# A change to a kernel

A Trainium2 kernel in raw Bass. Each change is traced through the code before it is run; then its result is given, and at the end why.

## The inputs

From the reference program:

~~~python
D_MODEL = 1024
BATCH = 1
SEQ = 512
DEPTH = 2
DEC_BATCH = 8
DEC_SEQ = 1
PAST_LEN = 4096
PAGE_SIZE = 128
ML_HEADS = 4
ML_DH = 128
ML_W = ML_HEADS * ML_DH
GLA_HEADS = 4
GLA_DK = 64
GLA_DV = 128
GLA_KW = GLA_HEADS * GLA_DK
GLA_VW = GLA_HEADS * GLA_DV
GLA_RANK = 16
GLA_TAU = 16.0
POOL_GROUPS = 4
POOL_GDIM = 128
POOL_W = POOL_GROUPS * POOL_GDIM
POOL_WINDOWS = (2, 4, 8, 16)
POOL_BUF = 15
N_BRANCH = 3
CHUNK = 64
D_FF = 2816
N_EXPERTS = 8
TOP_K = 2
D_FF_EXPERT = 1408
N_DENSE = (DEPTH + 1) // 2
N_MOE = DEPTH // 2
EPS = 1e-6
NEG = -1e30
IN_SPLITS = (ML_W, ML_W, ML_W, ML_HEADS, ML_HEADS, ML_W,
             GLA_KW, GLA_KW, GLA_VW, GLA_RANK, GLA_VW,
             POOL_W, N_BRANCH * D_MODEL)
D_IN = sum(IN_SPLITS)
kernel_name = 'hybrid_mlstm_gla_pool_decoder_step'
~~~

The reference program's inputs, by name, type and shape:

~~~text
x_prompt: float32 [1, 512, 1024]
x_sample: float32 [8, 1, 1024]
state_mlstm_C: float32 [2, 8, 4, 128, 128]
state_mlstm_n: float32 [2, 8, 4, 128]
state_mlstm_m: float32 [2, 8, 4]
state_gla_S: float32 [2, 8, 4, 64, 128]
state_pool_buf: float32 [2, 8, 15, 512]
norm1_g: float32 [2, 1024]
w_in: float32 [2, 1024, 7192]
mlstm_if_bias: float32 [2, 2, 4]
mlstm_norm_g: float32 [2, 512]
gla_gate_w: float32 [2, 16, 256]
gla_gate_b: float32 [2, 256]
gla_norm_g: float32 [2, 512]
pool_w: float32 [2, 4, 128, 128]
pool_scale: float32 [2, 512]
w_branch: float32 [2, 3, 512, 1024]
w_out: float32 [2, 1024, 1024]
norm2_g: float32 [2, 1024]
ffn_wg: float32 [1, 1024, 2816]
ffn_wu: float32 [1, 1024, 2816]
ffn_wd: float32 [1, 2816, 1024]
router_w: float32 [1, 1024, 8]
moe_wg: float32 [1, 8, 1024, 1408]
moe_wu: float32 [1, 8, 1024, 1408]
moe_wd: float32 [1, 8, 1408, 1024]
final_norm_g: float32 [1024]
~~~

## The kernel

This version passes the check below. Parts that the changes do not touch are left out, as marked.

~~~python
from contextlib import ExitStack
import numpy as np
import concourse.bass as bass
from concourse import mybir
F32 = mybir.dt.float32
F32R = mybir.dt.float32r
ALU = mybir.AluOpType
ACT = mybir.ActivationFunctionType
AX = mybir.AxisListType
P = 128
DEPTH = 2
D = 1024
# ... lines 13 to 22 left out
E = 8
NJ = 16
FE_TILES = 1408 // P
CAP = 160
WIDE = 192
REST = CAP - P
PASSES = NJ - 2
SLOTS = (PASSES + 1) * CAP
# ... lines 31 to 44 left out
ROUTER = LAYER1 + S_MIX
MOE0 = ROUTER + 1
N_SLABS = MOE0 + E * S_JOB
# ... lines 48 to 62 left out
C_ID, C_ONE, C_NEG, C_KEEP, C_SEL, C_INV, C_IOTA = 0, 128, 256, 384, 512, 1024, 1088
# ... lines 64 to 69 left out
        self.sem, self.end, n = sem, {}, 0
# ... lines 71 to 74 left out
    def after(self, name, rep=0):
        return rep * self.total + self.end[name]
JOB_PLACE = [i % RAW for i in range(6 * RAW)] + [i % (RAW - 1) for i in range(S_JOB - 6 * RAW)]
def place(n):
    return n % RAW if n < MOE0 else (MOE0 + JOB_PLACE[(n - MOE0) % S_JOB]) % RAW
def arrivals(n, j=0):
    before = sum(place(m) == place(n) for m in range(n + 1))
    a_turn = range(MOE0, MOE0 + S_JOB) if n >= MOE0 else range(FF_TURN)
    return 16 * before + j * (16 * sum(place(m) == place(n) for m in a_turn))
def turn(n):
    return S_JOB if n >= MOE0 else FF_TURN
def down_slab(f):
    return 3 * f + 4 if f < FE_TILES - 1 else S_JOB - 1
def rests(n, j=0):
    return n + 1 + j * (S_JOB if n >= MOE0 else FF_TURN)
# ... lines 90 to 95 left out
def decoder(nc, slabs, x_in, vectors, if_bias, gate_w, pool_w, consts, ml_m0, ml_n0, ml_C0,
# ... lines 97 to 103 left out
    ps = ctx.enter_context(nc.psum_tensor("ps", [P, 8, 512], F32))
# ... lines 105 to 120 left out
    ones = con[:, C_ONE:C_ONE + P]
    neg_mask = con[:, C_NEG:C_NEG + P]
    keep_mask = con[:, C_KEEP:C_KEEP + P]
# ... lines 124 to 165 left out
    S = sb("S", [P, 2, P], where=gla_a)
# ... lines 167 to 236 left out
    yt = sb("yt", [P, 2, D], where=moe)
    hg = sb("hg", [P, KT, 2 * CAP], F32R, where=moe)
# ... lines 239 to 242 left out
    rank = sb("rank", [P, 5, E], where=moe)
    first_at = sb("first_at", [P, 5], where=moe)
    first_root = sb("first_root", [P, 5], where=moe)
    sel_t = sb("sel_t", [P, 5, E], where=moe)
    pick = sb("pick", [P, 2, 5, E], where=moe)
    comb = sb("comb", [P, 5, E], where=moe)
    red = sb("red", [P, 5], where=moe)
# ... lines 250 to 265 left out
    gsum = sb("gsum", [P, CAP], where=moe)
    usum = sb("usum", [P, CAP], where=moe)
    msig = sb("msig", [P, CAP], where=moe)
    ma = sb("ma", [P, 2, CAP], where=moe)
    ma_parts = sb("ma_parts", [P, 2, 2 * CAP], F32R, where=moe)
# ... lines 271 to 283 left out
    gain_diag_ready, gain_row_ps, gain_row_ready = sem("gain_diag"), sem("gain_row_ps"), sem("gain_row")
# ... lines 285 to 290 left out
        sem(n) for n in ("st_S", "st_C", "st_nm", "st_Cs", "st_ns", "st_Ss", "st_pu", "st_y", "st_keep"))
    g = Steps(sem("gla"), loga_pe=1, y=2, abs=2, exp=1, ln=1, loga=1, scan=8, diff=8, clip=1, e=5,
              qk=11, turn=TT, copy=TT, turnk=TT, copyk=TT + 1)
    gc = Steps(sem("gla_chunk"), att=1, mask=1, sin=2, o=1, ocopy=1, su=4, ns=2)
# ... lines 295 to 298 left out
    ml = Steps(sem("mlstm"), turn=1, copies=2, dm=1, exps=7, scol=1, sc01=1, p01=2, sc23=1, p23=2,
               vw=1, out=1, cst=2, absd=1, maxd=1, rec=1,
               scaled=TT, back=1, h=1)
# ... lines 302 to 319 left out
    rt = Steps(sem("routing"), logits=1, turn=1, lt=2, cmp=2, tie=1, rank=1, sum=1, picks=3, mask=1,
               counted=1, pass1=1, pass2=1, pass3=1, ends=1, first=1, base=1, slot=1, prod=1, sumslot=1,
               index=1, past=1, expert=1, tables=3)
    wt = Steps(sem("shares"), norm=1, mx=1, sub=1, exp=1, tot=1, rtot=1, prob=1, mine=1, p2=1, two=1, rtwo=1,
               share=1, masks=6, parts=2, ordered=1)
    h_rows_ready = sem("h_rows_ready")
    x_turned, x_rows_ready, x_rows_by_dve = sem("x_turned"), sem("x_rows_ready"), sem("x_rows_by_dve")
    sqrt_table, root_ready, totals_ready = sem("sqrt_table"), sem("root_ready"), sem("totals_ready")
    first_weighed, first_found, chosen_ready = sem("first_weighed"), sem("first_found"), sem("chosen_ready")
# ... lines 329 to 337 left out
    y_main, tail_table = sem("y_main"), sem("tail_table")
    y_copied, y_added, y_stored, all_stored = (sem(n) for n in ("y_copied", "y_added", "y_stored", "all_stored"))
# ... lines 340 to 355 left out
        at = N_GATES * l + k
# ... lines 357 to 367 left out
        if first_merge <= i < S_BRANCH:
            mp, at = divmod(i - first_merge, 6)
            return slabs[l * LAYER1 + first_merge + 6 * mp + (4, 5, 0, 2, 1, 3)[at]]
        return slabs[n]
    def gate_kept(l, k):
        return gate_stored[k % 2], 16 * (N_GATES // 2 * l + k // 2 + 1)
    def split_whole(n, j=0):
        return lo_ready, rests(n, j)
    def out_ps(o):
        return ps[:, 2 * (o % 2):2 * (o % 2) + 2, 0:HALF]
    def gathered_ps(b):
        return ps[:, 2 * b:2 * b + 2].rearrange("p b (a c) -> p b a c", a=2)[:, :, :, 0:P]
    def hg_part(b, lo):
        return hg[:, 4 * b:4 * b + 4, CAP * lo:CAP * lo + P].rearrange("p (b a) c -> p b a c", a=2)
    def out_sums():
        return ps[:, 6:8, 0:2 * (P + 1)].rearrange("p a (b c) -> p a b c", c=P + 1)[:, :, :, P]
    def gathered_rest():
        return ps[:, 2:4, P:2 * P].rearrange("p a (b c) -> p a b c", c=REST)
    def hg_rest(lo):
        return hg[:, :, CAP * lo + P:CAP * (lo + 1)].rearrange("p (b a) c -> p a b c", a=2)
    def tile_rows(i):
        return P if i < 4 else NS_TOK
    def pair(i):
        return (6, 0, 2, 6, 0)[i]
    def chosen(i):
        return second[0:tile_rows(i), i, 0:CAP]
    def first_gathered_ps(kk):
        return ps[:, (0, 1, 2, 3, 6, 7, 4, 5)[kk], 0:CAP]
    def first_gathered_at(kk):
        return (first_gathered, kk + 1) if kk < KT - 2 else (gathered, kk - KT + 3)
    def first_hi_at(kk):
        return (first_hi, kk + 1) if kk < KT - 3 else (hg_hi_ready, kk - KT + 4)
    def first_lo_at(kk):
        return first_lo if kk < KT - 3 else hg_lo_ready
    def x_rows_at(i):
        return (x_rows_by_dve, 1) if i == 3 else (x_rows_ready, min(i, 3) + 1)
    def tail_pair(i):
        return (6, 2, 4, 0)[i % 4]
    def root_diag(i):
        return gain_row[0:tile_rows(i), P * i:P * i + tile_rows(i)]
    def gain_of(r):
        return vec[:, r // 2, (V_N1, V_N2)[r % 2]:][:, 0:KT]
    def halves(ap):
        return ap.rearrange("p (a b) -> p a b", a=2)
    def mixers_done(l):
        return ((po.sem, po.after("y3", l)), (st_S, 16 * (l + 1)), (st_Ss, 32 * (l + 1)),
                (st_C, 16 * H * (l + 1)), (st_nm, 48 * (l + 1)), (st_Cs, 16 * H * (l + 1)),
                (st_ns, 16 * (l + 1)))
    @block.sync
    def _(sp):
        sp.dma_start(vec[:], vectors).then_inc(vectors_in, 16)
        def load(n):
            if n >= RAW:
                sp.wait_ge(*split_whole(slab_before(n)))
            sp.dma_start(raw[:, place(n)], slab_source(n)).then_inc(arrived[place(n)], 16)
# ... lines 423 to 440 left out
        for n in range(turns_from + FF_TURNS * FF_TURN, MOE0 + RAW):
            load(n)
        sp.wait_ge(rt.sem, rt.after("tables"))
        passes_sp = sp.value_load(jt[:, NJ:NJ + 1], min_val=E, max_val=PASSES)
        with sp.Fori(0, passes_sp) as j:
            own = sp.value_load(jt[:, bass.ds(j, 1)], min_val=0, max_val=(E - 1) * S_JOB)
            after = sp.value_load(jt[:, bass.ds(j + 1, 1)], min_val=0, max_val=(E - 1) * S_JOB)
            for i in range(RAW, S_JOB + RAW):
                n = MOE0 + i
# ... lines 450 to 461 left out
    def _(pool):
# ... lines 463 to 489 left out
        for l in range(DEPTH):
# ... lines 491 to 501 left out
            for j in range(2):
                pool.dma_start(Ss[:, j], gla_S0[l, j]).then_inc(S_in_s[j], 16)
                for half in range(2):
                    own = v_rows[l, 2 * j + half].rearrange("b e -> (b e)").unsqueeze(0)
                    pool.dma_start(vb[64 * half:64 * half + 64, j].rearrange("p b e -> p (b e)"),
                                   own.to_broadcast([64, NS_TOK * P])).then_inc(vb_in[j], 16)
# ... lines 508 to 523 left out
            for h in range(H):
# ... lines 525 to 533 left out
                if h == 2:
                    pool.wait_ge(den_stored, 16 * (l + 1))
                    pool.dma_start(rec_b[:].rearrange("p b h -> p (b h)"),
                                   den_rows[l].to_broadcast([P, NS_TOK * H])).then_inc(rec_in, 16)
# ... lines 538 to 544 left out
            def across(to, a, h, landed):
                own = kq_rows[l, a, h].rearrange("b e -> (b e)").unsqueeze(0)
                pool.dma_start(to[:, h % 2].rearrange("p b e -> p (b e)"),
                               own.to_broadcast([P, NS_TOK * P])).then_inc(landed[h % 2], 16)
# ... lines 549 to 564 left out
                pool.wait_ge(s, n)
            for k in range(N_GATES):
                if k >= GATE_PLACES:
                    before = k - GATE_PLACES
                    if before < 2 * H:
                        pool.wait_ge(gated, 2 * H * l + before + 1)
                    else:
                        pool.wait_ge(*evac(l * O_LAYER1 + branch_out(before)))
                pool.wait_ge(*gate_kept(l, k))
                at, back = gate_back(l, k)
                pool.dma_start(gs[:, at], gates_kept[l, k]).then_inc(back[0], 16)
            if l == 0:
                for k in range(N_GATES - 2, N_GATES):
                    pool.wait_ge(*evac(branch_out(k)))
                nc.gpsimd.memset(zeros[:], 0.0).then_inc(zeros_ready, 1)
                pool.wait_ge(zeros_ready, 1)
                pool.dma_start(slots.rearrange("s d -> (s d)").rearrange("(p n c) -> p n c", p=P, c=ZEROS),
                               zeros[:].unsqueeze(1).to_broadcast([P, 25, ZEROS])).then_inc(
                                   slots_zeroed, 16)
                pool.wait_ge(slots_zeroed, 16)
        def load_rows(first):
            pool.dma_start(rows_in[:], slots[bass.ds(first, P)]).then_inc(rows_loaded, 16)
            for b in range(4):
                pool.dma_start(rest_in[REST * b:REST * (b + 1)],
                               slots[bass.ds(first + P, REST), D // 4 * b:D // 4 * (b + 1)]).then_inc(
# ... lines 590 to 595 stand in the diff
            pool.wait_ge(h_rows_ready, i + 1)
            for k in range(2):
                pool.indirect_dma_start(slots, bass.IndirectOffsetOnAxis(ap=index[rws, k, i:i + 1], axis=0),
                                        first[rws, i], None).then_inc(dispatched, 16)
        pool.wait_ge(dispatched, 160)
        pool.wait_ge(rt.sem, rt.after("tables"))
        last = pool.value_load(jt[:, NJ + 1:NJ + 2], min_val=E - 1, max_val=PASSES - 1)
        def store_y(j, landed):
            pool.wait_ge(y_main, j + 2)
            pool.dma_start(slots[bass.ds(j * CAP, P)], yt[:, 0]).then_inc(landed, 16)
            pool.wait_ge(y_added, j + 2)
            pool.dma_start(slots[bass.ds(j * CAP + P, REST)], yt[0:REST, 1]).then_inc(landed, 16)
        def rows_back(to, k, i, landed):
            rws = slice(0, tile_rows(i))
            pool.indirect_dma_start(to[rws, i], None, slots,
                                    bass.IndirectOffsetOnAxis(ap=order[rws, k, i:i + 1], axis=0)).then_inc(
                                        landed[i], 16)
        with pool.Fori(0, last) as j:
            pool.wait_ge(gathered, j * 2 + 2)
            load_rows(j * CAP + CAP)
            store_y(j, y_stored)
        pool.wait_ge(gathered, last * 2 + 2)
        load_rows(last * CAP + CAP)
        def stored(value, n):
            pool.wait_ge(y_stored, value)
# ... lines 621 to 631 left out
    def _(act):
# ... lines 633 to 648 left out
        def norm(r):
# ... lines 650 to 653 left out
            nc.scalar.activation(rs[:, 0], rs[:, 0], ACT.Exp, scale=-0.5).then_inc(rs_steps, 1)
# ... lines 655 to 668 left out
        def gla(l):
# ... lines 670 to 675 left out
            nc.scalar.activation(dec[:], dec[:], ACT.Exp, scale=-1.0).then_inc(g.sem, 1)
            act.wait_ge(rows.sem, rows.after("abs", l))
            nc.scalar.activation(row_M[:], row_M[:], ACT.Exp, scale=-1.0).then_inc(rows.sem, 1)
# ... lines 679 to 687 left out
            nc.scalar.activation(ge[:, 0], mid, ACT.Exp, scale=1.0 / 16).then_inc(g.sem, 1)
            nc.scalar.activation(ge[:, 1], end, ACT.Exp, scale=1.0 / 16).then_inc(g.sem, 1)
            nc.scalar.activation(ea[:], la[:, :, NP_TOK:T], ACT.Exp, scale=1.0 / 16).then_inc(g.sem, 1)
            act.wait_ge(g.sem, g.after("clip", l) + 3)
            nc.scalar.activation(dec[:, :, 0:NP_TOK], la[:, :, 0:NP_TOK], ACT.Exp,
                                 scale=1.0 / 16).then_inc(g.sem, 1)
            act.wait_ge(g.sem, g.after("clip", l) + 4)
            nc.scalar.activation(la[:, :, 0:NP_TOK], la[:, :, 0:NP_TOK], ACT.Exp,
# ... lines 696 to 707 left out
            for tt in range(TT):
# ... lines 709 to 714 left out
                if tt == 2:
                    act.wait_ge(rows.sem, rows.after("m", l))
                    nc.scalar.activation(row_f[:, 0:NP_TOK], row_b[:, 0:NP_TOK], ACT.Exp,
# ... lines 718 to 721 left out
        def mlstm(l):
            act.wait_ge(rows.sem, rows.after("sdiff", l))
            nc.scalar.activation(w3[:], w3[:], ACT.Exp).then_inc(rows.sem, 1)
            fill(4)
            for h in range(H):
# ... lines 727 to 732 left out
                for tt in range(TT):
                    nc.scalar.activation(wgt[:, tt, token_tile(tt)], dm[:, tt], ACT.Exp,
                                         bias=acol[:, tt, h:h + 1]).then_inc(ml.sem, 1)
                for tt in range(TT - 1):
                    rest = slice((tt + 1) * P, NP_TOK)
                    nc.scalar.activation(wgt[:, tt, rest], ps[:, 6, rest], ACT.Exp,
# ... lines 739 to 762 left out
        def head_norm(l):
# ... lines 764 to 781 left out
            for t in range(0, 8, 2):
                nc.scalar.activation(mixed[:, t:t + 2], mixed[:, t:t + 2], ACT.Exp,
# ... lines 784 to 793 left out
        def gate_sigmoid(l, k):
            at, back = gate_back(l, k)
            act.wait_ge(*back)
# ... lines 797 to 813 left out
        def merge(l, nb, ob):
# ... lines 815 to 828 left out
            for m in range(KT):
# ... lines 830 to 834 left out
                if l == 1 and m == 2:
                    act.wait_ge(gain_row_ps, 1)
                    nc.scalar.activation(gain_row[:].rearrange("p (a d) -> p a d", a=2), ps[:, 6:8],
                                         ACT.Copy).then_inc(gain_row_ready, 1)
# ... lines 839 to 856 left out
                    square(2, m)
                    m += 1
        def gathered_hi(p, b):
            act.wait_ge(gathered, p * 2 + (2 - b))
            nc.scalar.activation(hg_part(b, 0), gathered_ps(b), ACT.Copy).then_inc(hg_hi_ready, 1)
            if b:
                nc.scalar.activation(hg_rest(0), gathered_rest(), ACT.Copy).then_inc(hg_hi_ready, 1)
        def x_rows(i):
            rws = tile_rows(i)
            act.wait_ge(x_turned, i + 1)
            nc.scalar.activation(xt[0:rws, i].rearrange("p (a d) -> p a d", a=2),
                                 ps[0:rws, pair(i):pair(i) + 2], ACT.Copy).then_inc(x_rows_ready, 1)
        def routing():
            split_hi(ROUTER + 2)
            nc.scalar.activation(msig[0:1, 0:1], eps[0:1], ACT.Sqrt).then_inc(sqrt_table, 1)
            act.wait_ge(ssq_ready, 4)
            act.wait_ge(lt_cleared, 1)
            for rws, tiles in ((slice(0, P), slice(0, 4)), (slice(0, NS_TOK), slice(4, 5))):
                nc.scalar.activation(rs_col[rws, tiles], ps[rws, 3, tiles], ACT.Sqrt,
                                     bias=eps[rws], scale=1.0 / D).then_inc(rs_col_steps, 1)
            for i in (0, 1, 2, 4):
                x_rows(i)
            split_hi(MOE0 + 2)
            for kk in range(KT):
# ... lines 881 to 888 stand in the diff
            for f in range(FE_TILES):
                if f > 1:
                    split_hi(s0 + gate_slab(f) + 2, j)
                elif f == 0:
                    act.wait_ge(sqrt_table, 1)
                    nc.scalar.activation(msig[0:1, 0:1], eps[0:1], ACT.Sigmoid).then_inc(table_loaded, 1)
                    split_hi(s0 + gate_slab(f) + 3, j)
                act.wait_ge(m_sum, f0 + (f + 1))
                if f == 0:
                    act.wait_ge(table_loaded, j + 1)
                nc.scalar.activation(msig[:], gsum[:], ACT.Sigmoid).then_inc(m_sig, 1)
                if f > 1:
                    split_hi(s0 + gate_slab(f) + 3, j)
                if f == 0:
                    split_hi(s0 + down_slab(0), j)
                elif f < last:
                    split_hi(s0 + down_slab(f - 1) + 2, j)
                act.wait_ge(m_act, f0 + (f + 1))
                nc.scalar.activation(ma_parts[:, f % 2, 0:CAP], ma[:, f % 2], ACT.Copy).then_inc(m_hi, 1)
                if f == 0:
                    split_hi(s0 + down_slab(0) + 1, j)
            split_hi(s0 + down_slab(last - 1) + 2, j)
            gathered_hi(j + 1, 1)
            gathered_hi(j + 1, 0)
            split_hi(s0 + down_slab(last) + 2, j)
            split_hi(s0 + 2, j + 1)
            act.wait_ge(slab_done, j * S_JOB + (s0 + S_JOB))
            act.wait_ge(y_stored, j * 32 + 16)
            act.wait_ge(y_added, j + 1)
            nc.scalar.activation(yt[0:REST, 1].rearrange("p (a d) -> p a d", a=2), ps[0:REST, 6:8],
                                 ACT.Copy).then_inc(y_copied, 1)
# ... lines 920 to 931 left out
        for kk in range(KT):
# ... lines 933 to 935 left out
        for kk in range(KT):
            square(0, kk)
        for l in range(DEPTH):
# ... lines 939 to 948 left out
            else:
                routing()
                act.wait_ge(rt.sem, rt.after("tables"))
# ... lines 952 to 957 left out
    def _(dve):
# ... lines 959 to 961 left out
        def split_lo(n, j=0):
            dve.wait_ge(hi_ready, j * turn(n) + (n + 1))
            tt_op(w_lo[:, n % SPL], raw[:, place(n)], w_hi[:, n % SPL].bitcast(F32),
                  ALU.subtract).then_inc(lo_ready, 1)
# ... lines 966 to 979 left out
        def inputs(l, nb, ob):
            for i in range(Z_Q):
                n, o = nb + i, ob + i
                if i != 1:
                    split_lo(n + 2)
                out_done(n)
                if i == Z_SMALL:
# ... lines 987 to 989 left out
                    split_lo(nb + 3)
# ... lines 991 to 1004 left out
        def gla(l):
# ... lines 1006 to 1040 left out
            for tt in range(TT):
# ... lines 1042 to 1045 left out
                inc(tt_op(att[:], ps[:, 4].rearrange("p (h t) -> p h t", t=P),
                          keep_mask.unsqueeze(1).to_broadcast([P, H, P]), ALU.mult))
# ... lines 1048 to 1080 left out
        def by_token(state, factors):
            return tt_op(state, state, factors.unsqueeze(2).to_broadcast([P, NS_TOK, P]), ALU.mult)
# ... lines 1083 to 1135 left out
        def mlstm(l):
            for h in range(H):
# ... lines 1138 to 1145 left out
                inc(tt_op(dm[:], ps[:, 6].rearrange("p (a d) -> p a d", d=P),
                          neg_mask.unsqueeze(1).to_broadcast([P, TT, P]), ALU.add))
# ... lines 1148 to 1161 left out
                inc(tt_op(vw[:], vt[:, :, 0:P], wcol[:].unsqueeze(2).to_broadcast([P, TT, P]), ALU.mult))
# ... lines 1163 to 1167 left out
                at("back")
# ... lines 1169 to 1171 left out
        def sample_norms(l):
# ... lines 1173 to 1175 left out
            over_heads = lambda w: w.unsqueeze(2).to_broadcast([NS_TOK, H, P])
# ... lines 1177 to 1224 left out
        def fill(k):
            for _ in range(k):
# ... lines 1227 to 1230 left out
                split_lo(fills[1] * LAYER1 + Z_Q + i + 2)
# ... lines 1232 to 1247 left out
        def gates(l):
# ... lines 1249 to 1256 left out
            for k in range(2 * H):
# ... lines 1258 to 1271 left out
                elif k == LAST_FILL:
                    fill(2 * N_FILL - fills[0])
                    split_lo(l * LAYER1 + S_BRANCH + 2)
# ... lines 1275 to 1299 left out
        def merge(l, nb, ob):
            for mp in range(KT // 2):
                for s in range(3):
                    n = nb + S_BRANCH + 3 * mp + s
                    if n > nb + S_BRANCH:
                        split_lo(n + 2)
# ... lines 1306 to 1310 left out
            for m in range(KT):
                n, o = nb + S_OUT + m, ob + O_OUT + m
                split_lo(n + 2)
# ... lines 1314 to 1318 left out
                if l == 1 and m == 0:
                    tt_op(rows_in[:].rearrange("p (a d) -> p a d", a=KT),
                          ident.unsqueeze(1).to_broadcast([P, KT, P]),
                          gain_of(3).unsqueeze(2).to_broadcast([P, KT, P]), ALU.mult).then_inc(
# ... lines 1323 to 1330 left out
        def hidden_tiles(nf, of, j, tiles):
            for t in range(tiles):
                o, f = of + 2 * t, j * FF_TILES + (t + 1)
                split_lo(nf + 2 * t + 2, j)
# ... lines 1335 to 1338 left out
                split_lo(nf + 2 * t + 3, j)
# ... lines 1340 to 1350 left out
        def feed_forward(nf, of):
# ... lines 1352 to 1356 left out
            for s in range(F_TILES):
                split_lo(nf + S_DOWN + s + 2)
# ... lines 1359 to 1376 left out
        def routing():
            split_lo(ROUTER + 2)
            nc.vector.memset(rs_col[:], 1.0).then_inc(lt_cleared, 1)
            at = lambda name, more=0: dve.wait_ge(rt.sem, rt.after(name) + more)
            inc = lambda ins: ins.then_inc(rt.sem, 1)
# ... lines 1382 to 1389 left out
            other = lt[:].unsqueeze(2).to_broadcast([P, 5, E, E])
            own = lt[:].unsqueeze(3).to_broadcast([P, 5, E, E])
# ... lines 1392 to 1395 left out
            inc(tt_op(rk4[1], rk4[1], tie.unsqueeze(1).to_broadcast([P, 5, E, E]), ALU.mult))
            at("tie")
            inc(tt_op(rk[:, 0], rk[:, 0], rk[:, 1], ALU.add))
            at("rank")
            inc(nc.vector.tensor_reduce(rank[:].rearrange("p t e -> p (t e)"), rk[:, 0], AX.X, ALU.add))
            at("sum")
            inc(ts_op(sel_t[:], rank[:], 2.0, None, ALU.is_lt))
            inc(ts_op(pick[:, 0], rank[:], 0.0, None, ALU.is_equal))
            inc(ts_op(pick[:, 1], rank[:], 1.0, None, ALU.is_equal))
            at("picks")
            inc(ts_op(sel_t[:, 4], sel_t[:, 4], keep_mask[:, NS_TOK - 1:NS_TOK], None, ALU.mult))
            dve.wait_ge(rs_col_steps, 2)
            nc.vector.reciprocal(rs_col[:], rs_col[:]).then_inc(root_ready, 1)
            dve.wait_ge(root_ready, 1)
            tt_op(first_root[:], sel_t[:, :, 0], rs_col[:], ALU.mult).then_inc(first_weighed, 1)
            dve.wait_ge(x_turned, 4)
            nc.vector.tensor_copy(xt[:, 3].rearrange("p (a d) -> p a d", a=2),
                                  ps[:, pair(3):pair(3) + 2]).then_inc(x_rows_by_dve, 1)
            at("counted")
            nc.vector.tensor_copy(first_at[:], ps[:, 4, 64:64 + 5 * E].rearrange(
                "p (t e) -> p t e", e=E)[:, :, 0]).then_inc(first_found, 1)
            dve.wait_ge(first_found, 1)
            dve.wait_ge(first_weighed, 1)
            for i in range(5):
# ... lines 1420 to 1425 stand in the diff
            at("pass1")
            inc(stt_op(passes[:], n, float(2 * CAP), passes[:], ALU.is_gt, ALU.add))
            at("pass2")
            inc(stt_op(passes[:], n, float(3 * CAP), passes[:], ALU.is_gt, ALU.add))
            at("pass3")
            inc(nc.vector.tensor_tensor_scan(ends[:], passes[:], passes[:], 0.0, ALU.add, ALU.bypass))
            at("ends")
            inc(tt_op(slot_base[:], ends[:], passes[:], ALU.subtract))
            at("first")
            inc(ts_op(slot_base[:], slot_base[:], float(CAP), -1.0, ALU.mult, ALU.add))
            at("base")
            inc(tt_op(slot[:], ps[:, 4, 64:64 + 5 * E].rearrange("p (t e) -> p t e", e=E),
                      slot_base[:].unsqueeze(1).to_broadcast([P, 5, E]), ALU.add))
            at("slot")
            inc(tt_op(picked[:], pick[:], slot[:].unsqueeze(1).to_broadcast([P, 2, 5, E]), ALU.mult))
            at("prod")
            inc(nc.vector.tensor_reduce(index_f[:], picked[:], AX.X, ALU.add))
            at("sumslot")
            inc(nc.vector.tensor_copy(index[:], index_f[:]))
            inc(tt_op(past[:], iota[0:1, 0:NJ].unsqueeze(2).to_broadcast([1, NJ, E]),
                      ends[0:1].unsqueeze(1).to_broadcast([1, NJ, E]), ALU.is_ge))
            at("past")
            inc(nc.vector.tensor_reduce(expert[:], past[:], AX.X, ALU.add))
            at("expert")
# ... lines 1450 to 1459 stand in the diff
            at("tables")
        def h_row(i):
            rws = slice(0, tile_rows(i))
# ... lines 1463 to 1469 stand in the diff
            at("norm")
            inc(nc.vector.tensor_reduce(red[:], lt[:], AX.X, ALU.max))
# ... lines 1472 to 1477 stand in the diff
            inc(nc.vector.reciprocal(red[:], red[:]))
            at("rtot")
# ... lines 1480 to 1485 stand in the diff
            inc(tt_op(red[:], share[:, 0], share[:, 1], ALU.add))
            at("two")
            inc(nc.vector.reciprocal(red[:], red[:]))
            at("rtwo")
            inc(tt_op(share[:], share[:], red[:].unsqueeze(1).to_broadcast([P, 2, 5]), ALU.mult))
            at("share")
            inc(tt_op(order_f[:, 0], index_f[:, 0], index_f[:, 1], ALU.min))
            inc(tt_op(order_f[:, 1], index_f[:, 0], index_f[:, 1], ALU.max))
            for a in range(2):
                inc(tt_op(is_low[:, 0, a], index_f[:, a], index_f[:, 1 - a], ALU.is_lt))
                inc(tt_op(is_low[:, 1, a], index_f[:, a], index_f[:, 1 - a], ALU.is_ge))
            at("masks")
            inc(nc.vector.tensor_copy(order[:], order_f[:]))
            inc(tt_op(is_low[:], is_low[:], share[:].unsqueeze(1).to_broadcast([P, 2, 2, 5]), ALU.mult))
            at("parts")
            inc(tt_op(share[:], is_low[:, :, 0], is_low[:, :, 1], ALU.add))
            at("ordered")
        def addends(b):
            return ps[:, b, 0:2 * CAP].rearrange("p (a c) -> p c a", a=2)
        def expert_pass(j):
            s0, f0 = MOE0, j * FE_TILES
            last = FE_TILES - 1
            for f in range(FE_TILES):
                if f > 1:
                    split_lo(s0 + gate_slab(f) + 2, j)
                dve.wait_ge(slab_done, j * S_JOB + (s0 + gate_slab(f) + 1))
# ... lines 1512 to 1518 stand in the diff
                if f == 1:
                    split_lo(s0 + down_slab(0) + 2, j)
                elif 1 < f < last:
                    split_lo(s0 + gate_slab(f) + 3, j)
                dve.wait_ge(slab_done, j * S_JOB + (s0 + gate_slab(f) + 2))
                nc.vector.tensor_reduce(usum[:], addends(b + 1), AX.X, ALU.add).then_inc(m_up, 1)
                dve.wait_ge(m_up, f0 + (f + 1))
                tt_op(ma[:, f % 2], ma[:, f % 2], usum[:], ALU.mult).then_inc(m_act, 1)
                if f == last:
                    split_lo(s0 + gate_slab(f) + 3, j)
                elif f == 0:
                    split_lo(s0 + down_slab(0), j)
                elif f > 1:
                    split_lo(s0 + down_slab(f - 1) + 2, j)
                lo_of_act(f, f0)
                if f == 0:
                    add_rest(j + 1)
                    split_lo(s0 + down_slab(0) + 1, j)
            split_lo(s0 + down_slab(last - 1) + 2, j)
            gathered_lo(j + 1, 1)
            gathered_lo(j + 1, 0)
            split_lo(s0 + down_slab(last) + 2, j)
# ... lines 1541 to 1546 stand in the diff
            tt_op(rest_rows, rest_rows, ps[REST:2 * REST, 6:8], ALU.add).then_inc(y_added, 1)
        def lo_of_act(f, f0):
            dve.wait_ge(m_hi, f0 + (f + 1))
            for cols, lo_at in ((slice(0, P), CAP + REST), (slice(P, CAP), CAP)):
                tt_op(ma_parts[:, f % 2, lo_at:lo_at + cols.stop - cols.start], ma[:, f % 2, cols],
                      ma_parts[:, f % 2, cols].bitcast(F32), ALU.subtract).then_inc(m_lo, 1)
        def last_norm():
            for i in range(5):
                rws = slice(0, tile_rows(i))
                dve.wait_ge(first_in[i], 16)
                if i == 0:
                    dve.wait_ge(x_rows_ready, 4)
                stt_op(xt[rws, i], first[rws, i], share[rws, 0, i:i + 1], xt[rws, i], ALU.mult,
                       ALU.add).then_inc(low_added, 1)
            for i in range(8):
                if i < 5:
                    rws = slice(0, tile_rows(i))
                    dve.wait_ge(second_in[i], 16)
                    dve.wait_ge(low_added, i + 1)
                    stt_op(xt[rws, i], second[rws, i], share[rws, 1, i:i + 1], xt[rws, i], ALU.mult,
                           ALU.add).then_inc(both_added, 1)
                if 1 <= i < 6:
                    rws = slice(0, tile_rows(i - 1))
                    dve.wait_ge(fin_root, i)
                    nc.vector.reciprocal(rst[rws, i - 1:i], rst[rws, i - 1:i]).then_inc(fin_rs, 1)
# ... lines 1572 to 1574 left out
                if i > 2:
# ... lines 1576 to 1578 left out
                    tt_op(x[:, :, P * (i - 3):P * (i - 3) + rws],
                          ps[:, b:b + 2].rearrange("p b (a c) -> p (b a) c", c=P)[:, :, 0:rws],
                          vec[:, 1, V_FN:V_FN + KT].unsqueeze(2).to_broadcast([P, KT, rws]),
                          ALU.mult).then_inc(fin_out, 1)
        fills = [0, 0]
        dve.wait_ge(vectors_in, 16)
        split_lo(0)
        for kk in range(KT):
            gained_lo(0, kk)
        split_lo(1)
        for kk in range(KT):
            add_square(0, kk)
        dve.wait_ge(loaded, 32)
        for l in range(DEPTH):
            nb, ob = l * LAYER1, l * O_LAYER1
            inputs(l, nb, ob)
            fills[:] = 0, l, False
            gla(l)
            gla_decode(l)
            mlstm_columns(l)
            mlstm(l)
            mlstm_decode(l)
            fill(4)
            gates(l)
            merge(l, nb, ob)
            if l == 0:
                feed_forward(S_MIX, O_MIX)
# ... lines 1606 to 1614 stand in the diff
        last_norm()
    @block.tensor
    def _(pe):
        mm = nc.tensor.matmul
        def exact(out, a, b, start=True, stop=True):
            return mm(out, a, b, start=start, stop=stop, skip_group_check=True)
        def tile_product(out, slot, tile, in_hi, in_lo, kk, first, last):
            for wgt_part, in_part, ends in ((w_hi, in_hi, 0), (w_hi, in_lo, 0), (w_lo, in_hi, 1)):
                for hf in range(2):
                    ins = mm(out[:, hf], wgt_part[:, slot, tile], in_part[:, kk, HALF * hf:HALF * (hf + 1)],
                             start=first and not ends and in_part is in_hi, stop=last and bool(ends))
            return ins
        def slab_ready(n, j=0):
            pe.wait_ge(*split_whole(n, j))
        def out_free(o, j=0):
            if o >= 2:
                pe.wait_ge(*evac(o - 2, j))
        def slab_to_out(n, o, in_hi, in_lo, ready=None, j=0, squares_at=None):
            slab_ready(n, j)
            out_free(o, j)
            for kk in range(KT):
                if ready is not None:
                    pe.wait_ge(ready[0], 8 * ready[1] + kk + 1)
                ins = tile_product(out_ps(o), n % SPL, kk, in_hi, in_lo, kk, kk == 0, kk == KT - 1)
                if squares_at and kk == KT - 3:
                    mean_squares(squares_at)
            ins.then_inc(slab_done, 1)
        def mean_squares(r):
            pe.wait_ge(squares_used, 8 * (r + 1))
            for hf in range(2):
                ins = exact(ps[:, 4 + hf, 0:HALF], ones, rs[:, 1, HALF * hf:HALF * (hf + 1)])
            ins.then_inc(ssq_ready, 1)
        def token_squares():
            pe.wait_ge(squares_used, 32)
            for i in range(5):
                rws = tile_rows(i)
                ins = exact(ps[0:rws, 3, i:i + 1], rs[:, 1, P * i:P * i + rws], ones[:, 0:1])
            ins.then_inc(ssq_ready, 1)
        def gla(l, ob):
            pe.wait_ge(ggw_in, 16 * (l + 1))
            pe.wait_ge(small_scaled, 3 * (l + 1))
            for j in range(2):
                for hf in range(2):
                    ins = exact(ps[:, 4 + 2 * j + hf, 0:HALF], ggw[:, j * P:(j + 1) * P],
# ... lines 1659 to 1680 left out
            for tt in range(TT):
# ... lines 1682 to 1684 left out
                for h in range(H):
                    exact(ps[:, 4, h * P:(h + 1) * P], gk[:, h // 2, token_tile(tt)],
                          qz[:, h, token_tile(tt)])
                for j in range(2):
                    ins = exact(ps[:, 5, 256 * j:256 * (j + 1)], gkt[:, tt, j * P:(j + 1) * P],
# ... lines 1690 to 1693 left out
                for h in range(H):
                    out = ps[:, 6, h * P:(h + 1) * P]
                    exact(out, gvt[:, tt, h * P:(h + 1) * P], att[:, h], True, False)
                    ins = exact(out, S_in[:, h // 2], qz[:, h, token_tile(tt)], False, True)
                ins.then_inc(gc.sem, 1)
                fill(1)
        def gla_decode(l):
            for j in range(2):
# ... lines 1702 to 1706 left out
                for b in range(NS_TOK):
                    ins = exact(ps[:, 6, 2 * b:2 * b + 2], Ss[:, j, b], qz[:, 2 * j:2 * j + 2, NP_TOK + b])
                ins.then_inc(dg.sem, 1)
        def mlstm(l):
# ... lines 1711 to 1721 left out
            for h in range(H):
                exact(ps[:, 5, 24 * h:24 * h + 24], select[:, h], w3[:].rearrange("h a b -> h (a b)"))
# ... lines 1724 to 1733 left out
            for h in range(H):
# ... lines 1735 to 1744 left out
                exact(ps[:, 6], select[:, h], row_M[:, 0:NP_TOK]).then_inc(ml.sem, 1)
                fill(2)
                at("scol")
                for tt in range(2):
                    ins = exact(ps[:, 4 + tt, 0:NP_TOK - tt * P], k[:, h, token_tile(tt)],
# ... lines 1750 to 1753 left out
                for tt in range(2, 4):
                    c = 256 * (tt - 2)
                    ins = exact(ps[:, 4, c:c + NP_TOK - tt * P], k[:, h, token_tile(tt)],
# ... lines 1757 to 1760 left out
                for tt in range(TT):
                    c = (P + 1) * (tt % 2)
                    for ts in range(tt + 1):
                        exact(ps[:, 6 + tt // 2, c:c + P + 1], wgt[:, ts, token_tile(tt)], vt[:, ts],
                              ts == 0, ts == tt)
                for tt in range(TT):
                    exact(ps[:, 5, 0:P], vw[:, tt], kt[:, tt], tt == 0, tt == TT - 1)
                for tt in range(TT):
                    ins = exact(ps[0:1, 5, P:2 * P], wcol[:, tt:tt + 1], kt[:, tt], tt == 0, tt == TT - 1)
# ... lines 1770 to 1776 left out
                for hf in range(2):
                    ins = exact(ps[:, 4 + hf, 0:HALF], pw[:, h], pd[:, HALF * hf:HALF * (hf + 1)])
# ... lines 1779 to 1782 left out
        def head_norm(l):
            pe.wait_ge(po.sem, po.after("y3", l))
            for t in range(8):
# ... lines 1786 to 1789 left out
                for hf in range(2):
                    ins = exact(ps[:, 4 + 2 * (t % 2) + hf, 0:HALF], ones,
# ... lines 1792 to 1809 left out
        def merge(l, nb, ob):
# ... lines 1811 to 1822 left out
            for m in range(KT):
                slab_to_out(nb + S_OUT + m, ob + O_OUT + m, mixed_hi, mixed_lo,
                            None if m else (mixed_lo_ready, l))
                if l == 1 and m == 1:
                    pe.wait_ge(gain_diag_ready, 1)
                    for hf in range(2):
                        ins = exact(ps[:, 6 + hf], ones, rows_in[:, 512 * hf:512 * (hf + 1)])
# ... lines 1830 to 1848 left out
                        pe.wait_ge(act_lo, F_TILES)
                    ins = tile_product(out_ps(o), n % SPL, tile, a_hi, a_lo, f, f == 0, f == F_TILES - 1)
                ins.then_inc(slab_done, 1)
        def gather(p, b):
            if b:
                pe.wait_ge(rows_loaded, p * 80)
                for c in range(2):
                    nc.tensor.transpose(ps[:, 2 + c, P:2 * P], rest_in[:, c * P:(c + 1) * P], ident)
            for m in range(4 * b, 4 * b + 4):
                ins = nc.tensor.transpose(ps[:, m // 2, 256 * (m % 2):256 * (m % 2) + P],
                                          rows_in[:, m * P:(m + 1) * P], ident)
            ins.then_inc(gathered, 1)
        def turn_tile(i, of, turned):
            rws = tile_rows(i)
            for kk in range(KT):
                ins = nc.tensor.transpose(ps[0:rws, pair(i) + kk // 4, P * (kk % 4):P * (kk % 4 + 1)],
                                          of[:, kk, P * i:P * i + rws], ident)
            ins.then_inc(turned, 1)
        def routing():
            slab_to_out(ROUTER, O_ROUTER, h_hi, h_lo, (h_lo_ready, 3))
            token_squares()
            at = lambda name: pe.wait_ge(rt.sem, rt.after(name))
            at("logits")
            for i in range(5):
                rws = P if i < 4 else NS_TOK
# ... lines 1874 to 1908 stand in the diff
                ins.then_inc(first_gathered_at(kk)[0], 1)
        def slab_ready_of(j, i):
            pe.wait_ge(*split_whole(MOE0 + i, j))
        def expert_pass(j):
            s0, f0 = MOE0, j * FE_TILES
            def gate_or_up(f, i):
                s = gate_slab(f) + i
                slab_ready_of(j, s)
                out = ps[:, 2 * (f % 2) + i]
                if s == 0:
                    pe.wait_ge(hg_lo_ready, j * 3 + 3)
                for kk in range(KT):
                    mm(out[:, 0:2 * CAP], w_hi[:, (s0 + s) % SPL, kk], hg[:, kk], start=kk == 0,
                       stop=False, skip_group_check=True)
                    ins = mm(out[:, 0:CAP], w_lo[:, (s0 + s) % SPL, kk], hg[:, kk, 0:CAP],
                             start=False, stop=kk == KT - 1, skip_group_check=True)
                ins.then_inc(slab_done, 1)
            def down(f):
                s = down_slab(f)
                slab_ready_of(j, s)
                pe.wait_ge(m_lo, 2 * (f0 + (f + 1)))
                parts, slot_n = ma_parts[:, f % 2], (s0 + s) % SPL
                for a, (at, w) in enumerate(((0, w_hi), (0, w_lo), (CAP + REST, w_hi))):
                    for hf_ in range(2):
# ... lines 1933 to 1936 left out
                for a, w in enumerate((w_hi, w_lo)):
                    for hf_ in range(2):
                        ins = mm(ps[0:2 * REST, 6 + hf_], parts[:, P:CAP + REST],
# ... lines 1940 to 1942 left out
            for f in range(FE_TILES):
# ... lines 1944 to 1950 left out
                if f == 1:
                    pe.wait_ge(y_main, j + 1)
# ... lines 1953 to 1958 left out
        for l in range(DEPTH):
# ... lines 1960 to 1975 left out
            else:
                routing()
                gather_first()
                pe.wait_ge(rt.sem, rt.after("tables"))
# ... lines 1980 to 1982 left out
        for i in range(5):
# ... lines 1984 to 1987 left out
            for kk in range(KT):
                ins = exact(ps[:, tail_pair(i) + kk // 4, P * (kk % 4):P * (kk % 4) + rws],
# ... lines 1990 to 1993 left out
    kk, m = w.shape
# ... lines 1995 to 2037 left out
def _constants():
# ... lines 2039 to 2049 left out
    con[:, C_PART:C_PART + 2 * NJ] = (np.arange(P)[:, None, None] + CAP * np.arange(NJ)[:, None] +
# ... lines 2051 to 2107 left out
~~~

## The check

Each version is built for the chip and then run in the instruction-level simulator with its race detector on. The run must end, and the outputs must be finite and agree with the reference within bounds. A version can fail by a data race, a semaphore race, a deadlock, NaN or inf, wrong values, a read of memory that it has not written, or a refusal by the build. The simulator fills memory that was never written with NaN and refuses most reads of bytes that still belong to an earlier tile.

## Change 1, to the kernel above

~~~diff
--- before.py
+++ after.py
@@ -590,6 +590,8 @@
                                    rows_loaded, 16)
         pool.wait_ge(rt.sem, rt.after("index"))
         nc.gpsimd.memset(rst[:], 0.0).then_inc(rst_cleared, 1)
+        nc.gpsimd.memset(rank[:], 0.0).then_inc(y_main, 1)
+        nc.gpsimd.memset(yt[0:REST, 1], 0.0).then_inc(y_copied, 1)
         pool.dma_start(yt[0:1, 0, 0:64], consts[0:1, 0:64]).then_inc(y_stored, 16)
         for i in range(5):
             rws = slice(0, tile_rows(i))
@@ -881,8 +883,9 @@
                 act.wait_ge(*first_gathered_at(kk))
                 nc.scalar.activation(hg[:, kk, 0:CAP], first_gathered_ps(kk), ACT.Copy,
                                      scale=gain_of(3)[:, kk:kk + 1]).then_inc(first_hi_at(kk)[0], 1)
-            act.wait_ge(wt.sem, wt.after("sub"))
-            nc.scalar.activation(comb[:], comb[:], ACT.Exp).then_inc(wt.sem, 1)
+                if kk == 5:
+                    act.wait_ge(wt.sem, wt.after("sub"))
+                    nc.scalar.activation(comb[:], comb[:], ACT.Exp).then_inc(wt.sem, 1)
         def expert_pass(j):
             s0, f0 = MOE0, j * FE_TILES
             last = FE_TILES - 1
@@ -1420,6 +1423,9 @@
                 rws = slice(0, tile_rows(i))
                 ts_op(chosen(i), iota[rws, 1:CAP + 1], first_at[rws, i:i + 1], first_root[rws, i:i + 1],
                       ALU.is_equal, ALU.mult).then_inc(chosen_ready, 1)
+            dve.wait_ge(gain_row_ready, 1)
+            h_row(0)
+            h_row(1)
             dve.wait_ge(totals_ready, 1)
             n = ps[:, 5, 0:E]
             inc(ts_op(passes[:], n, float(CAP), 1.0, ALU.is_gt, ALU.add))
@@ -1450,10 +1456,11 @@
             inc(ts_op(jt[:, 0:NJ], expert[:], float(E - 1), float(S_JOB), ALU.min, ALU.mult))
             inc(nc.vector.tensor_copy(jt[:, NJ:NJ + 1], ends[0:1, E - 1:E]))
             inc(ts_op(jt[:, NJ + 1:NJ + 2], ends[0:1, E - 1:E], -1.0, None, ALU.add))
-            dve.wait_ge(gain_row_ready, 1)
+            beside = (None, None, lambda: h_row(2), lambda: h_row(3), shares_begin,
+                      lambda: split_lo(MOE0 + 2), lambda: h_row(4), shares_middle)
             for kk in range(KT):
-                if kk < 5:
-                    h_row(kk)
+                if beside[kk]:
+                    beside[kk]()
                 dve.wait_ge(*first_hi_at(kk))
                 stt_op(hg[:, kk, CAP:2 * CAP], first_gathered_ps(kk), gain_of(3)[:, kk:kk + 1],
                        hg[:, kk, 0:CAP].bitcast(F32), ALU.mult, ALU.subtract).then_inc(first_lo_at(kk), 1)
@@ -1463,7 +1470,7 @@
             dve.wait_ge(*x_rows_at(i))
             stt_op(first[rws, i], xt[rws, i], rs_col[rws, i:i + 1], gain_row[rws], ALU.mult,
                    ALU.mult).then_inc(h_rows_ready, 1)
-        def shares():
+        def shares_begin():
             at = lambda name: dve.wait_ge(wt.sem, wt.after(name))
             inc = lambda ins: ins.then_inc(wt.sem, 1)
             inc(tt_op(lt[:], lt[:], rs_col[:].unsqueeze(2).to_broadcast([P, 5, E]), ALU.mult))
@@ -1472,6 +1479,10 @@
             at("mx")
             wide = red[:].unsqueeze(2).to_broadcast([P, 5, E])
             inc(tt_op(comb[:], lt[:], wide, ALU.subtract))
+        def shares_middle():
+            at = lambda name: dve.wait_ge(wt.sem, wt.after(name))
+            inc = lambda ins: ins.then_inc(wt.sem, 1)
+            wide = red[:].unsqueeze(2).to_broadcast([P, 5, E])
             at("exp")
             inc(nc.vector.tensor_reduce(red[:], comb[:], AX.X, ALU.add))
             at("tot")
@@ -1480,6 +1491,9 @@
             inc(tt_op(comb[:], comb[:], wide, ALU.mult))
             at("prob")
             inc(tt_op(picked[:], pick[:], comb[:].unsqueeze(1).to_broadcast([P, 2, 5, E]), ALU.mult))
+        def shares_end():
+            at = lambda name: dve.wait_ge(wt.sem, wt.after(name))
+            inc = lambda ins: ins.then_inc(wt.sem, 1)
             at("mine")
             inc(nc.vector.tensor_reduce(share[:], picked[:], AX.X, ALU.add))
             at("p2")
@@ -1512,7 +1526,6 @@
                 b = 2 * (f % 2)
                 nc.vector.tensor_reduce(gsum[:], addends(b), AX.X, ALU.add).then_inc(m_sum, 1)
                 if f == 0:
-                    split_lo(s0 + 2, j)
                     split_lo(s0 + gate_slab(f) + 3, j)
                 dve.wait_ge(m_sig, f0 + (f + 1))
                 tt_op(ma[:, f % 2], gsum[:], msig[:], ALU.mult).then_inc(m_gate, 1)
@@ -1541,6 +1554,7 @@
             dve.wait_ge(slab_done, j * S_JOB + (s0 + S_JOB))
             dve.wait_ge(y_stored, j * 32 + 16)
             nc.vector.tensor_copy(yt[:, 0].rearrange("p (a d) -> p a d", a=2), ps[:, 4:6]).then_inc(y_main, 1)
+            split_lo(s0 + 2, j + 1)
         def add_rest(n):
             dve.wait_ge(y_copied, n)
             rest_rows = yt[0:REST, 1].rearrange("p (a d) -> p a d", a=2)
@@ -1606,9 +1620,7 @@
             else:
                 routing()
                 passes_dve = dve.value_load(jt[:, NJ:NJ + 1], min_val=E, max_val=PASSES)
-                shares()
-                nc.vector.memset(rank[:], 0.0).then_inc(y_main, 1)
-                nc.vector.memset(yt[0:REST, 1], 0.0).then_inc(y_copied, 1)
+                shares_end()
                 with dve.Fori(0, passes_dve) as j:
                     expert_pass(j)
                 add_rest(passes_dve + 1)
@@ -1874,35 +1886,36 @@
                 ins = nc.tensor.transpose(ps[0:rws, 4, E * i:E * (i + 1)], lrow[:, P * i:P * i + rws],
                                           ident[0:E, 0:E])
             ins.then_inc(rt.sem, 1)
-            def count_chosen():
-                at("mask")
-                sel = sel_t[:].rearrange("p t e -> p (t e)")
-                exact(ps[:, 4, 64:64 + 5 * E], keep_mask, sel, True, False)
-                for back in range(1, 5):
-                    ins = exact(ps[:, 4, 64 + E * back:64 + 5 * E], ones, sel[:, 0:E * (5 - back)], False,
-                                back == 4)
-                ins.then_inc(rt.sem, 1)
-                for t in range(5):
-                    ins = exact(ps[:, 5, 0:E], ones, sel[:, E * t:E * (t + 1)], t == 0, t == 4)
-                ins.then_inc(totals_ready, 1)
             for i in range(5):
                 if i == 2:
                     pe.wait_ge(rs_col_steps, 2)
                 if i == 3:
                     pe.wait_ge(x_rows_ready, 1)
                 if i == 4:
-                    count_chosen()
+                    at("mask")
+                    sel = sel_t[:].rearrange("p t e -> p (t e)")
+                    exact(ps[:, 4, 64:64 + 5 * E], keep_mask, sel, True, False)
+                    for back in range(1, 5):
+                        ins = exact(ps[:, 4, 64 + E * back:64 + 5 * E], ones, sel[:, 0:E * (5 - back)], False,
+                                    back == 4)
+                    ins.then_inc(rt.sem, 1)
                     pe.wait_ge(x_rows_ready, 2)
                 turn_tile(i, x, x_turned)
+        def count_all():
+            sel = sel_t[:].rearrange("p t e -> p (t e)")
+            for t in range(5):
+                ins = exact(ps[:, 5, 0:E], ones, sel[:, E * t:E * (t + 1)], t == 0, t == 4)
+            ins.then_inc(totals_ready, 1)
         def gather_first():
-            pe.wait_ge(x_rows_ready, 4)
-            pe.wait_ge(x_rows_by_dve, 1)
             for kk in range(KT):
+                if kk == 1:
+                    count_all()
                 if kk == KT - 2:
                     pe.wait_ge(rt.sem, rt.after("slot"))
                 for i in range(5):
                     rws = tile_rows(i)
                     if kk == 0:
+                        pe.wait_ge(*x_rows_at(i))
                         pe.wait_ge(chosen_ready, i + 1)
                     ins = exact(first_gathered_ps(kk), xt[0:rws, i, kk * P:(kk + 1) * P], chosen(i),
                                 i == 0, i == 4)
~~~

### Trace

1. The hunks, in order.
 - Pool, after `rt.after("index")`: adds memsets of `rank` (+1 on `y_main`) and `yt[0:REST, 1]` (+1 on `y_copied`).
 - ACT `routing`: the Exp on `comb` moves from after the `kk` loop into trip 5.
 - DVE `routing`: `h_row(0)` and `h_row(1)`, with the `gain_row_ready` wait, now run before `totals_ready`.
 - DVE `hg` loop: a `beside` table of eight entries replaces `if kk < 5: h_row(kk)`.
 - `shares` becomes `shares_begin`, `shares_middle` and `shares_end`.
 - DVE `expert_pass`: `split_lo(s0 + 2, j)` leaves f = 0, and `split_lo(s0 + 2, j + 1)` is added at the end of the pass.
 - The two DVE memsets before the Fori are dropped.
 - PE: `count_chosen` is split. The bank 4 count stays at i = 4 and the bank 5 totals become `count_all` at kk = 1. The two whole waits at the head of `gather_first` become `pe.wait_ge(*x_rows_at(i))` inside kk = 0.

2. Pool memset of `rank`: can it run while DVE still reads `rank`? The readers are the three `ts_op` of `picks`. DVE passes `at("picks")` before it goes on to `index`, and Pool waits for `index`. The reads are therefore complete.

3. `y_main` has two incrementing engines, Pool once and DVE at each pass end. Could DVE's first increment meet PE's `pe.wait_ge(y_main, j + 1)` at j = 0? DVE's copy first waits for `slab_done` up to `s0 + S_JOB`. PE reaches that count only after f = 1 of pass 0, where it has already waited for 1. Only Pool's increment can meet that wait.
 For `y_copied`, ACT's first increment waits for `y_added >= 1`. That comes from `add_rest(1)`, which itself waits for `y_copied >= 1`. The order holds there too. The memset of `yt[0:REST, 1]` and the small DMA to `yt[0:1, 0, 0:64]` touch different halves of `yt`. Both memsets are in SBUF, which Pool can write.

4. The Exp at kk = 5: can ACT and DVE block each other? ACT issues hi 0 to 5, then waits for `sub`. DVE runs `shares_begin` at kk = 4, before it waits for `first_hi_at(4)`; its earlier trips need only hi 0 to 3, which ACT has issued. `sub` therefore arrives. DVE's `shares_middle` at kk = 7 waits for `exp`, which ACT issues before its own trip 6. At kk = 5 `split_lo(MOE0 + 2)` waits for a hi split that ACT makes before its loop. There is no cycle.

5. The share pieces keep their wait chain: `sub`, then `exp`, `tot`, and so on, through to `mine` at the head of `shares_end`. `wide` is rebuilt from the same `red`. The old whole `shares` is replaced at its one printed call.

6. `h_row(0)` and `h_row(1)` earlier: `rs_col` is complete at `dve.wait_ge(root_ready, 1)`, and `x_rows_at(0)` and `x_rows_at(1)` need counts 1 and 2. The place of `first` in memory is in left-out lines, so any alias with another buffer is not judged.

7. `count_all` at kk = 1 writes `ps[:, 5, 0:E]`. DVE reads it for `passes`, and bank 5 is next written at kk = 7, behind `rt.after("slot")`. DVE issues `slot` only after `ends` is built from those counts, so that reuse is ordered. DVE's wait for `totals_ready` needs PE's kk = 0, which needs `chosen_ready` 1 to 5; DVE has issued those before it waits. No deadlock follows.

8. `split_lo(s0 + 2, j + 1)` at pass end: ACT's `split_hi(s0 + 2, j + 1)` stands in its own pass end, so the hi count arrives. DVE's split follows its own wait for `s0 + S_JOB`, so PE has finished the old tile in that slot.

9. Now the waits removed from `gather_first`: `x_rows_ready >= 4` and `x_rows_by_dve >= 1`, both before any matmul. They did two jobs. They made `xt` complete, and they also showed that the PSUM banks holding the turned tiles had been read. `pair(i)` is (6, 0, 2, 6, 0), so tile 4 is turned into banks 0 and 1. `first_gathered_ps(0)` is `ps[:, 0, 0:CAP]`, which is bank 0 columns 0:160. Does a new wait keep kk = 0 away from bank 0 until tile 4 has been copied out?

10. PE by hand: `turn_tile(4, x, x_turned)` writes `ps[0:NS_TOK, 0:2]` and brings `x_turned` to 5. Then kk = 0, i = 0 waits for `x_rows_at(0)`, which is `x_rows_ready >= 1`. That was already met, since PE waited for 2 before turning tile 4. Next it waits for `chosen_ready >= 1`, and then it issues a matmul with start set (`i == 0`) into bank 0, on all 128 partitions.
 The reader is ACT in `x_rows(4)`: `act.wait_ge(x_turned, i + 1)` with value 5, then a Copy from `ps[0:rws, 0:2]` that adds the fourth `x_rows_ready`. PE waits for 4 only at kk = 0, i = 4, after the matmuls for i = 0 to 3 have written bank 0. At i = 2 it waits for 3, which is tile 2. At i = 3 it waits for the DVE copy of tile 3.

11. Could `chosen_ready` carry the missing edge? DVE writes chosen(0) after `first_found` and `first_weighed`. Behind these stand `counted`, `rs_col_steps` and `x_turned >= 4`. PE makes `counted` before it even turns tile 4, and ACT makes `rs_col_steps` before any `x_rows`. None of them follows `x_rows(4)`. Nothing on DVE's side waits for `x_rows_ready` 4 before those increments, so no path exists.

12. PE's write and ACT's read therefore touch the same bytes, bank 0 partitions 0:NS_TOK, columns 0:160, with no ordering between them. The Trainium skill's PSUM page says that a TensorE write and a ScalarE read of one bank and quadrant at once raise a collision, and that the hardware does not arbitrate. If the matmul lands first, tile 4's rows in `xt` also receive gathered sums.

13. The remaining banks: kk = 1 uses bank 1 after the i = 4 wait, so tile 4's copy is complete. kk = 2 and 3 use banks 2 and 3 after `x_rows_ready` 3. kk = 4 and 5 use banks 6 and 7 after tile 3's `x_rows_by_dve`. Only kk = 0 on bank 0 is exposed.

14. Weighing: the moved memsets, the Exp and the share pieces are ordered by the lines quoted. The unordered pair on bank 0 exists on every schedule for a detector that goes by semaphore edges, and it comes before any value is compared. The forecast is a data race between the kk = 0 matmuls on PE and `x_rows(4)` on ACT.

Verdict before the run: it fails with a data race (chance of passing: 4 in 100).

### Result

The version failed with a data race.

~~~text
PsumBankConflict: PSUM bank conflict (core 0): Activation READ(ps) and the earlier PE WRITE(ps) both use PSUM bank 0, partitions 0-31, and nothing orders them: the earlier instruction is PE instruction #11254 and engine Activation is only synchronized with PE instructions through #11253.
Prior Instruction I-17735 :  PE Matmult wait:S[chosen_ready]>=1 out=[dt.float32@ps_set:[[4096, 128], [1, 160]]] in=[dt.float32@second_set:[[5120, 128], [1, 160]], dt.float32@xt_set:[[5120, 128], [1, 128]]] start_tensor_calc=True stop_tensor_calc=False tile_size=(128, 128) tile_position=(0, 0) 
Current Instruction I-3284 : ACT Activation wait:S[x_turned]>=5 out=[dt.float32@xt_set+4096:[[5120, 8], [1, 1024]]] in=[dt.float32@ps_set:[[4096, 8], [1, 1024]], 0, 1, 0] func=ActivationFunctionType.Copy  update:S[x_rows_ready]++1
~~~

## Trying a fix

Steps 9, 10 and 12 found this fault. PE instruction #11254 is the `kk == 0` matmul behind `chosen_ready` 1. The ACT Copy behind `x_turned` 5 is `x_rows(4)`, reading bank 0 on 8 partitions. A repair must place its fourth `x_rows_ready` before that first write.

~~~diff
--- before.py
+++ after.py
@@ -1908,4 +1908,5 @@
             ins.then_inc(totals_ready, 1)
         def gather_first():
+            pe.wait_ge(x_rows_ready, 4)
             for kk in range(KT):
                 if kk == 1:
~~~

The wait puts all four ACT copies, tile 4's read of banks 0 and 1 included, before the first gather matmul. ACT needs nothing later from PE to issue them, so no deadlock follows. The DVE wait stays at tile 3, and `count_all`, the moved splits and the share pieces stay as changed. What remains is a second fault hidden behind the first, for instance an alias of `first` or `yt` laid out in left-out lines. Chance of passing: 88 in 100.

The patched version passed the check.

The run confirms that the restored wait orders bank 0 in the simulator; the patched version was not run on a chip. It cures the fault and gives up the overlap of tile 4's copy with kk = 0, i = 0 to 3. "A repair must place" is too strong: `pair(4)` = 2, with PE waiting for count 3 before that turn, is another place, untested.

## Why change 1 failed

By the Trainium skill's PSUM page, a TensorE write and a ScalarE read of one bank and quadrant must be ordered. Before the change, `pe.wait_ge(x_rows_ready, 4)` at the head of `gather_first` protected bank 0. A chip (not run) could raise `PSUM_COLLISION` or copy overwritten rows into `xt`.

The trace in hindsight. Steps 9 to 11 decided it: `pair(4)` = 0 meets `first_gathered_ps(0)` = bank 0, the wait for i = 0 is already met, and `chosen_ready` carries no edge from `x_rows(4)`. The banks in step 13 are right.

Step 6 left a possible alias of `first` open, since its placement is left out. The patched version keeps the moved memsets, the Exp, the earlier `h_row` calls and the split share pieces, and its run reported no fault in any of them.

To carry over. When one wait ahead of a loop is spread into per-item waits, list for each instruction of the loop the memory that it writes (in PSUM by bank and quadrant), and check that the waits reached by then order it after the other engines' earlier accesses there, as well as after the arrival of its operands.
